# A change to a kernel

A Trainium2 kernel in raw Bass. Each change is traced through the code before it is run; then its result is given, and at the end why.

## The inputs

From the reference program:

~~~python
D_MODEL = 1024
BATCH = 1
SEQ = 512
DEPTH = 1
HEAD_DIM = 64
LRU_WIDTH = D_MODEL // 2
LRU_BLOCKS = 8
LRU_BLOCK_DIM = LRU_WIDTH // LRU_BLOCKS
CONV_WIDTH = 4
LRU_C = 8.0
NSA_HEADS = D_MODEL // 128
NSA_KV_HEADS = 2
NSA_GROUP = NSA_HEADS // NSA_KV_HEADS
NSA_WIDTH = NSA_HEADS * HEAD_DIM
NSA_KV_WIDTH = NSA_KV_HEADS * HEAD_DIM
CMP_LEN = 32
CMP_STRIDE = 16
SLC_LEN = 64
N_SELECT = 16
WINDOW = 512
SLC_Q_CHUNK = 32
FOX_HEADS = D_MODEL // 128
FOX_WIDTH = FOX_HEADS * HEAD_DIM
Q_BLOCK = 128
D_MIX = LRU_WIDTH + NSA_WIDTH + FOX_WIDTH
IN_SPLITS = (LRU_WIDTH, LRU_WIDTH,
             NSA_WIDTH, NSA_KV_WIDTH, NSA_KV_WIDTH, NSA_KV_WIDTH, NSA_KV_WIDTH, NSA_KV_WIDTH, NSA_KV_WIDTH,
             3 * NSA_HEADS, NSA_WIDTH,
             FOX_WIDTH, FOX_WIDTH, FOX_WIDTH, FOX_HEADS, FOX_WIDTH)
D_IN = sum(IN_SPLITS)
IN_OFFSETS = tuple(int(o) for o in np.cumsum(IN_SPLITS)[:-1])
NORM_EPS = 1e-6
NEG_INF = -1e30
FORCE_SCORE = 1e9
def setup_inputs(seed: int = 0) -> dict:
    key = jax.random.key(seed)
    ks = jax.random.split(key, 22)
    f32 = jnp.float32
    def nrm(k, shape, scale):
        return jax.random.normal(k, shape, f32) * scale
    L = DEPTH
    a0 = jax.random.uniform(ks[10], (L, LRU_WIDTH), f32, 0.9, 0.999)
    return {
        'x': nrm(ks[0], (BATCH, SEQ, D_MODEL), 1.0),
        'norm_g': 1.0 + nrm(ks[1], (L, D_MODEL), 0.1),
        'w_in': nrm(ks[2], (L, D_MODEL, D_IN), D_MODEL ** -0.5),
        'w_out': nrm(ks[3], (L, D_MIX, D_MODEL), D_MIX ** -0.5),
        'conv_w': nrm(ks[4], (L, CONV_WIDTH, LRU_WIDTH), CONV_WIDTH ** -0.5),
        'conv_b': nrm(ks[5], (L, LRU_WIDTH), 0.02),
        'lru_wa': nrm(ks[6], (L, LRU_BLOCKS, LRU_BLOCK_DIM, LRU_BLOCK_DIM), LRU_BLOCK_DIM ** -0.5),
        'lru_ba': nrm(ks[7], (L, LRU_WIDTH), 0.1),
        'lru_wx': nrm(ks[8], (L, LRU_BLOCKS, LRU_BLOCK_DIM, LRU_BLOCK_DIM), LRU_BLOCK_DIM ** -0.5),
        'lru_bx': nrm(ks[9], (L, LRU_WIDTH), 0.1),
        'lru_lambda': jnp.log(a0) - jnp.log1p(-a0),
        'nsa_q_g': 1.0 + nrm(ks[11], (L, HEAD_DIM), 0.1),
        'nsa_k_g': 1.0 + nrm(ks[12], (L, 3, HEAD_DIM), 0.1),
        'cmp_pe_k': nrm(ks[13], (L, CMP_LEN, HEAD_DIM), 0.1),
        'cmp_pe_v': nrm(ks[14], (L, CMP_LEN, HEAD_DIM), 0.1),
        'cmp_wk': nrm(ks[15], (L, CMP_LEN, HEAD_DIM, HEAD_DIM), (CMP_LEN * HEAD_DIM) ** -0.5),
        'cmp_wv': nrm(ks[16], (L, CMP_LEN, HEAD_DIM, HEAD_DIM), (CMP_LEN * HEAD_DIM) ** -0.5),
        'nsa_gate_b': nrm(ks[17], (L, 3 * NSA_HEADS), 0.1),
        'fox_q_g': 1.0 + nrm(ks[18], (L, HEAD_DIM), 0.1),
        'fox_k_g': 1.0 + nrm(ks[19], (L, HEAD_DIM), 0.1),
        'fox_f_b': 2.0 + nrm(ks[20], (L, FOX_HEADS), 0.5),
    }
def setup_inputs(seed=0):
    import zlib
    import numpy as np
    out = dict(_drawn_inputs(seed))
    spreads = {}
    factors = {'conv_b': 3.551,
     'lru_ba': 8.0,
     'lru_bx': 8.0,
     'nsa_q_g': 8.0,
     'nsa_k_g': 8.0,
     'cmp_pe_k': 8.0,
     'cmp_pe_v': 3.499,
     'nsa_gate_b': 8.0,
     'fox_q_g': 5.491,
     'fox_k_g': 5.369}
    for name, (base, spread) in spreads.items():
        noise = np.random.default_rng([zlib.crc32(name.encode()), seed]).standard_normal(out[name].shape)
        drawn = base * np.exp(spread * noise) if base else spread * noise
        out[name] = jnp.asarray(drawn.astype(out[name].dtype))
    for name, factor in factors.items():
        out[name] = (out[name] * factor).astype(out[name].dtype)
    return out
~~~

## The kernel

This version passes the check below. Parts that the changes do not touch are left out, as marked.

~~~python
from contextlib import ExitStack
import numpy as np
import concourse.bass as bass
from concourse import mybir
F32 = mybir.dt.float32
F32R = mybir.dt.float32r
BF16 = mybir.dt.bfloat16
ACT = mybir.ActivationFunctionType
ALU = mybir.AluOpType
AX = mybir.AxisListType
P = 128
SEQ, D = 512, 1024
HD = 64
KT = D // P
NT = SEQ // P
LRU_T = 512 // P
HEADS = 8
KVH = 2
GROUP = HEADS // KVH
CMP_LEN, CMP_STRIDE = 32, 16
N_CMP = (SEQ - CMP_LEN) // CMP_STRIDE + 1
CMP_PAD = 32
CONV = 4
D_MIX = 1536
ET = D_MIX // P
EPS = 1e-6
NEG = -1e30
CHUNKS = ([("u", j) for j in range(4)] + [("fg", 0), ("kc", 0), ("vc", 0), ("ks", 0), ("kw", 0)]
# ... lines 29 to 31 left out
N_IN = len(CHUNKS)
N_STREAM = N_IN + ET
AT = {x: c for c, x in enumerate(CHUNKS)}
NORMED = [c for c, (kind, _) in enumerate(CHUNKS) if kind in ("ks", "kw", "nq", "fq", "fk")]
TOKEN_MAJOR = ("vn", "vf")
NSA_END = AT["zl", 3] + 1
FOX_END = AT["zn", 3] + 1
RAW, HL = 3, 4
AHEAD = 3
T_LAG, V_LAG = 5, 7
VISITS = {0: (0,), 3: tuple(range(1, NT))}
TILES = (1, 2, 0, 0, 3, 1, 2, 3)
S_RING, P_RING, M_RING, R_RING = 4, 6, 8, 4
KEYS = 3 * P
PT_W = (NT - 1) * KEYS + NT * P
MIDDLE = 3
COLS = {"u": 0, "zl": 512, "nq": 1024, "kc": 1536, "vc": 1664, "ks": 1792, "vs": 1920, "kw": 2048, "vw": 2176,
        "gl": 2304, "zn": 2328, "fq": 2840, "fk": 3352, "vf": 3864, "fl": 4376, "zf": 4384}
CH = {}
# ... lines 51 to 54 left out
    CH[_n] = _at
    _at += _w
CH_W = _at
IDENT, BLOCK, CAUSAL, CMPMASK, CONST_W = 0, P, 2 * P, 3 * P, 3 * P + NT * CMP_PAD
FIRST_Z = AT["zn", 0]
TAIL_AT = (AT["vc", 0], AT["vc", 0], AT["ks", 0], AT["ks", 0], AT["kw", 0], AT["nq", 0], AT["vn", 0], AT["vn", 0])
OUT_ORDER = (2, 1, 0, 3)
STACK_LAG = 6
POOL_SQUARES = (1, 3, 5)
VECTOR_SQUARES = tuple(k for k in range(KT) if k not in POOL_SQUARES)
GAIN = {"ks": "ks_g", "kw": "kw_g", "nq": "nq_g", "fq": "fq_g", "fk": "fk_g"}
def program(nc, xT, x_tok, w_in, w_out, chan, const, lru_w, cmp_w, out):
    ctx = ExitStack()
    with ctx:
        def sem(name):
            return ctx.enter_context(nc.semaphore(name))
        def sb(name, shape, dt=F32, where=ctx):
            return where.enter_context(nc.sbuf_tensor(name, shape, dt))
# ... lines 73 to 76 left out
        chn = sb("chn", [P, CH_W])
# ... lines 78 to 100 left out
        k_cmp = sb("k_cmp", [HD, KVH, CMP_PAD])
        k_cmp_sq = sb("k_cmp_sq", [HD, KVH, CMP_PAD])
        k_cmp_y = sb("k_cmp_y", [HD, KVH, CMP_PAD])
        k_cmp_w = sb("k_cmp_w", [HD, KVH, CMP_PAD])
        v_nsa = sb("v_nsa", [P, NT, 2 * KVH * HD])
        o_nsa = sb("o_nsa", [P, HEADS // 2, SEQ])
        k_cmp_parts = sb("k_cmp_parts", [P, KVH, 2, CMP_PAD], F32R)
        k_cmp_h, k_cmp_l = k_cmp_parts[:, :, 0, :], k_cmp_parts[:, :, 1, :]
        v_cmp = sb("v_cmp", [HD, KVH, CMP_PAD])
        v_blocks = sb("v_blocks", [P, KVH, GROUP * HD])
        cmp_stat = sb("cmp_stat", [P, 3, HEADS])
        with ExitStack() as v:
            xh = sb("xh", [P, KT, SEQ], F32R, v)
            xl = sb("xl", [P, KT, SEQ], F32R, v)
            with ExitStack() as m:
                q_nsa = sb("q_nsa", [P, HEADS, SEQ], F32R, m)
                kh_nsa = sb("kh_nsa", [P, 2 * KVH, SEQ], F32R, m)
                kl_nsa = sb("kl_nsa", [P, 2 * KVH, SEQ], F32R, m)
                cmp_w_sb = sb("cmp_w_sb", [P, 2, CMP_LEN // 2, HD], F32, m)
                kv_cm = sb("kv_cm", [P, 2, SEQ], F32, m)
                kv_pair = sb("kv_pair", [P, KVH, SEQ], F32, m)
                kv_pe = sb("kv_pe", [P, 2, KVH, SEQ // 16, 8], F32, m)
                with ExitStack() as w:
                    x_raw = sb("x_raw", [P, KT, SEQ], F32, w)
                with ExitStack() as w:
                    u_pad = sb("u_pad", [P, LRU_T, SEQ + CONV - 1], F32, w)
                    xc = sb("xc", [P, LRU_T, SEQ], F32, w)
                    tau = sb("tau", [P, LRU_T, SEQ], F32, w)
                    ig = sb("ig", [P, LRU_T, SEQ], F32, w)
                    lru_w_sb = sb("lru_w_sb", [P, 2, LRU_T, P], F32, w)
                with ExitStack() as w:
                    v_fox = sb("v_fox", [P, NT, HEADS * HD], F32, w)
                    o_fox = sb("o_fox", [P, HEADS // 2, SEQ], F32, w)
                    probs = sb("probs", [P, P_RING - 2, SEQ], F32, w)
                    pT = sb("pT", [P, 2, 2, PT_W], F32, w)
            with ExitStack() as m:
                q_fox = sb("q_fox", [P, HEADS, SEQ], F32R, m)
# ... lines 138 to 145 left out
        bank = [ctx.enter_context(nc.psum_tensor(f"bank{i}", [P, SEQ], F32)) for i in range(8)]
        PROJ = (bank[6], bank[0], bank[1])
        AUX_A, AUX_B, MEAN = bank[2], bank[3], bank[4]
        NORM_W = bank[5]
        SCORE = (bank[4], bank[5], bank[6], bank[0])
        PT = (bank[7], bank[1])
        PTB = len(PT)
        OUT = (bank[2], bank[3])
        x_loaded = [sem(f"x_loaded{k}") for k in range(KT)]
        const_loaded, chan_loaded = sem("const_loaded"), sem("chan_loaded")
# ... lines 156 to 167 left out
        zl_sig, zl_done, sel_ready = sem("zl_sig"), sem("zl_done"), sem("sel_ready")
        ones_ready = sem("ones_ready")
        lru_sqrt, lru_seed = sem("lru_sqrt"), sem("lru_seed")
        lru_ix, lru_ixs, lru_h = sem("lru_ix"), sem("lru_ixs"), sem("lru_h")
        fg_act, gates_T, gates_ready, c_ready = sem("fg_act"), sem("gates_T"), sem("gates_ready"), sem("c_ready")
        kv_shifted = [sem("kv_shifted_k"), sem("kv_shifted_v")]
        kv_pe_ready, cmp_prod = sem("kv_pe_ready"), sem("cmp_prod")
        cmp_evac, cmp_sq, cmp_mean, cmp_std = sem("cmp_evac"), sem("cmp_sq"), sem("cmp_mean"), sem("cmp_std")
        k_cmp_n, k_cmp_hr, k_cmp_ready = sem("k_cmp_n"), sem("k_cmp_hr"), sem("k_cmp_ready")
        v_cmp_T, v_cmp_ready = sem("v_cmp_T"), sem("v_cmp_ready")
        sq_ready, norm_mean, norm_seed = sem("sq_ready"), sem("norm_mean"), sem("norm_seed")
        normed, h_ready, l_ready, stacked = sem("normed"), sem("h_ready"), sem("l_ready"), sem("stacked")
        cmp_s, cmp_shift, cmp_exp, cmp_p = sem("cmp_s"), sem("cmp_shift"), sem("cmp_exp"), sem("cmp_p")
# ... lines 181 to 188 left out
        def chain(eng, name):
            s, n = sem(name), [0]
            def link(ins):
                n[0] += 1
                ins.then_inc(s, 1)
                eng().wait_ge(s, n[0])
            return link
        def proj_units(c):
            return sum(1 if k not in TOKEN_MAJOR else NT if j % 2 == 0 else 0 for k, j in CHUNKS[:c])
        def proj_bank(unit):
            first = max(proj_units(c) for c in (0, NSA_END, FOX_END) if proj_units(c) <= unit)
            return PROJ[(unit - first) % len(PROJ)]
        def wait_bank(eng, unit):
            if unit >= len(PROJ):
                eng.wait_ge(proj_read, unit - len(PROJ) + 1)
        def nth_normed(c):
            return NORMED.index(c)
        def stack_copies(c):
            return sum(0 if CHUNKS[x][0] in ("nq", "fq") else 4 for x in NORMED[:c])
        def pool_square(k):
            return (sq, work, std)[POOL_SQUARES.index(k)][:, :]
        def half_of(s):
            return slice(s * HD, (s + 1) * HD)
        def key_planes(c, s):
            kind, j = CHUNKS[c]
            if kind == "fk":
                return kh_fox[:, 2 * j + s, :], kl_fox[:, 2 * j + s, :]
            k = s + (KVH if kind == "kw" else 0)
            return kh_nsa[:, k, :], kl_nsa[:, k, :]
        def operand_parts(c, s):
            kind, j = CHUNKS[c]
            own, other = half_of(s), half_of(1 - s)
            if kind in ("nq", "fq"):
                q = (q_nsa if kind == "nq" else q_fox)[:, 2 * j + s, :]
                return q[own, :], q[other, :]
            return tuple(plane[own, :] for plane in key_planes(c, s))
        def wait_slot(eng, c):
            k = c - HL
            if k >= N_IN:
                eng.wait_ge(w_used, k - N_IN + 1)
            elif k >= 0:
                eng.wait_ge(proj_done, proj_units(k + 1))
        pairs = [("nsa", i, b) for i in range(HEADS // 2) for b in (1, 2)] + [("fox", i, 0) for i in range(HEADS // 2)]
        PAIR_UNITS = 2 * NT
        NSA_UNITS, UNITS = HEADS * PAIR_UNITS, len(pairs) * PAIR_UNITS
        def unit(u):
            w, r = divmod(u, PAIR_UNITS)
            group, i, b = pairs[w]
            return group, 2 * i + r % 2, b, TILES[r]
        def scores_of(u):
            group, h, b, _ = unit(u)
            if group == "nsa":
                k = 2 * (b - 1) + h // GROUP
                return q_nsa[:, h, :], kh_nsa[:, k, :], kl_nsa[:, k, :]
            return q_fox[:, h, :], kh_fox[:, h, :], kl_fox[:, h, :]
        def values_of(w, side):
            group, i, b = pairs[w]
            h = 2 * i + side
            if group == "nsa":
                k = 2 * (b - 1) + h // GROUP
                return v_nsa[:, :, k * HD:(k + 1) * HD]
            return v_fox[:, :, h * HD:(h + 1) * HD]
        def out_of(w):
            group, i, _ = pairs[w]
            return i + (HEADS // 2 if group == "fox" else 0)
        def by_token(ap):
            return ap.rearrange("p (t q) -> p t q", t=NT)
        def older_outputs(i):
            return (2 * (i - 4), 2 * (i - 4) + 1)
        def split_outputs(e):
            order = [x for i in range(4, 8) for x in older_outputs(i) + ((LRU_T + i - 1,) if i > 4 else ())]
            return (order + [LRU_T + 7]).index(e) + 1
        def z_raw(i):
            return qr[:, i % 2, :] if i < 4 else probs[:, i - 4, :]
        def z_gated(i):
            return sq[:, :] if i < 4 else pT[:, (i - 4) // 2, i % 2, 0:SEQ]
        def output_tile(e):
            if e < LRU_T:
                return lambda y: y[:, e, :], y_lru[:, e, :]
            i = e - LRU_T
            return lambda y: y[:, e, :], o_nsa[:, i, :]
        def copied_by_act(u):
            return unit(u)[3] >= NT - 2
        def wait_pT(eng, u):
            if copied_by_act(u):
                eng.wait_ge(pT_act, sum(copied_by_act(x) for x in range(u + 1)))
            else:
                eng.wait_ge(pT_dve, sum(not copied_by_act(x) for x in range(u + 1)))
        def wait_pT_buffer(eng, u):
            w = u // PAIR_UNITS
            if w >= 2:
                eng.wait_ge(av_done, NT * (w - 1))
        def probs_of(u, a, b):
            slot = u % P_RING
            spare = {P_RING - 2: work, P_RING - 1: std}
            return spare[slot][:, a:b] if slot in spare else probs[:, slot, a:b]
        def pT_of(u):
            t = unit(u)[3]
            return pT[:, u // PAIR_UNITS % 2, u % 2, t * KEYS:t * KEYS + (t + 1) * P]
        def steps(first, last):
            return [(s, (lambda u: u if first <= u < last else None)) for s in range(first, last + V_LAG + PAIR_UNITS)]
        def values_step(first, last, s):
            w, r = divmod(s - V_LAG - PAIR_UNITS, PAIR_UNITS)
            return (w, VISITS[r]) if r in VISITS and first <= w * PAIR_UNITS < last else None
        block = ctx.enter_context(nc.Block())
        @block.sync
        def _(sp):
            def load_w(c):
                if c >= N_STREAM:
                    return
                if c >= RAW:
                    sp.wait_ge(wl_ready, c - RAW + 1)
                src = w_in[c] if c < N_IN else w_out[c - N_IN]
                sp.dma_start(raw[:, c % RAW, :], src).then_inc(raw_loaded[c % RAW], 16)
            def stack(c):
                n = nth_normed(c)
                sp.wait_ge(h_ready, 2 * n + 2)
                sp.wait_ge(l_ready, n + 1)
                for s in range(2):
                    own, other = half_of(s), half_of(1 - s)
                    for plane in key_planes(c, s):
                        sp.dma_start(plane[other, :].bitcast(F32), plane[own, :].bitcast(F32)).then_inc(stacked, 16)
            def pair_up(i):
                sp.wait_ge(proj_read, proj_units(AT["kc" if i == 0 else "vc", 0]) + 1)
                if i == 1:
                    sp.wait_ge(kv_pe_ready, 1)
                for g in range(KVH):
                    half = slice(g * HD, (g + 1) * HD)
                    sp.dma_start(kv_pair[0:HD, g, :], kv_cm[half, i, :]).then_inc(kv_shifted[i], 16)
                    sp.dma_start(kv_pair[HD:P, g, 0:SEQ - 1], kv_cm[half, i, 1:SEQ]).then_inc(kv_shifted[i], 16)
            for k in range(KT):
                sp.dma_start(x_raw[:, k, :], xT[:, k, :]).then_inc(x_loaded[k], 16)
                if k == 0:
                    sp.dma_start(chn[:, :], chan).then_inc(chan_loaded, 16)
                if k == KT // 2 - 1:
                    load_w(0)
            load_w(1)
            load_w(2)
            sp.dma_start(cst[:, :], const).then_inc(const_loaded, 16)
            sp.dma_start(cmp_w_sb[:, :, :, :], cmp_w).then_inc(cmp_w_loaded, 16)
            load_w(3)
            sp.wait_ge(xl_ready, KT)
            sp.wait_ge(x_sq, len(VECTOR_SQUARES))
            sp.wait_ge(x_sq_pool, len(POOL_SQUARES))
            sp.dma_start(lru_w_sb[:, :, :, :], lru_w).then_inc(lru_w_loaded, 16)
            for c in range(4, N_STREAM + 6):
                load_w(c)
                k = c - 5
                if 0 <= k < N_IN:
                    if CHUNKS[k][0] in ("kc", "vc"):
                        pair_up(0 if CHUNKS[k][0] == "kc" else 1)
                k = c - STACK_LAG
                if 0 <= k < N_IN and CHUNKS[k][0] in ("ks", "kw", "fk"):
                    stack(k)
                if c == N_IN + 4:
                    sp.wait_ge(proj_done, proj_units(N_IN))
                    sp.dma_start(x_res[:, :, :], x_tok).then_inc(res_loaded, 16)
            for n, t in enumerate(OUT_ORDER):
                for half in range(2):
                    cols = slice(half * 512, (half + 1) * 512)
                    sp.wait_ge(out_ready, 2 * n + half + 1)
                    sp.dma_start(out[t * P:(t + 1) * P, cols], y_out[:, t, cols]).then_inc(stored, 16)
            sp.wait_ge(stored, 16 * 2 * NT)
        @block.gpsimd
        def _(pool):
            nc.gpsimd.memset(ones, 1.0).then_inc(ones_ready, 1)
            nc.gpsimd.memset(eps1[:, :], EPS)
            nc.gpsimd.memset(half_eps[:, 0:1], -0.5 * EPS)
            nc.gpsimd.memset(half_eps[:, 1:2], -32 * EPS)
            nc.gpsimd.memset(eps64[:, :], 64 * EPS)
            nc.gpsimd.memset(one1[:, :], 1.0)
            nc.gpsimd.memset(c_parts[:, :], 0.0)
            nc.gpsimd.memset(k_cmp[:, :, :], 0.0)
            nc.gpsimd.memset(mask_row[:, 0:SEQ - P], 0.0)
            nc.gpsimd.memset(v_cmp[:, :, :], 0.0)
            nc.gpsimd.memset(v_blocks[:, :, :], 0.0).then_inc(small_consts, 1)
            for k in POOL_SQUARES:
                pool.wait_ge(x_loaded[k], 16)
                nc.gpsimd.tensor_tensor(pool_square(k), x_raw[:, k, :], x_raw[:, k, :], ALU.mult).then_inc(x_sq_pool, 1)
            def scale_probs(first, last):
                for u in range(first, last):
                    group, h, b, t = unit(u)
                    q, n = u // 2, (t + 1) * P
                    pool.wait_ge(rcp_ready, q + 1)
                    p = probs_of(u, 0, n)
                    gate = gates[:, t, 3 * h + b:3 * h + b + 1] if group == "nsa" else one1[:, :]
                    nc.gpsimd.tensor_scalar(p, p, rcp[:, q % R_RING, u % 2:u % 2 + 1], gate,
                                            ALU.mult, ALU.mult).then_inc(p_scaled, 1)
            pool.wait_ge(small_consts, 1)
            for c in range(N_STREAM):
                if c == NSA_END + AHEAD:
                    pool.wait_ge(gates_ready, 1)
                    scale_probs(0, NSA_UNITS)
                if c == FOX_END + AHEAD:
                    scale_probs(NSA_UNITS, UNITS)
                j = c - AHEAD - 1
                if 0 <= j < LRU_T:
                    pool.wait_ge(lru_sig, 2 * j + 2)
                    nc.gpsimd.tensor_tensor(ig[:, j, :], ig[:, j, :], xc[:, j, :], ALU.mult).then_inc(lru_ix, 1)
                j = c - AHEAD - 1 - LRU_T
                if 0 <= j < LRU_T:
                    pool.wait_ge(lru_sqrt, j + 1)
                    pool.wait_ge(lru_ix, j + 1)
                    nc.gpsimd.tensor_tensor(ig[:, j, :], ig[:, j, :], u_pad[:, j, 0:SEQ],
                                            ALU.mult).then_inc(lru_ixs, 1)
        @block.scalar
        def _(act):
            link = chain(lambda: act, "act_chain")
            def split(c):
                if c >= N_STREAM:
                    return
                act.wait_ge(raw_loaded[c % RAW], 16 * (c // RAW + 1))
                wait_slot(act, c)
                act.activation(wh[:, c % HL, :], raw[:, c % RAW, :], ACT.Copy).then_inc(wh_ready, 1)
            def ch(name, j=0):
                return chn[:, CH[name] + j:CH[name] + j + 1]
            def rsqrt_seed(x, scale, y, y2, w, rows=P):
                big = scale != 1.0
                link(act.activation(y, x, ACT.Ln, bias=(eps64 if big else eps1)[0:rows, :], scale=scale))
                link(act.activation(y, y, ACT.Exp, scale=-0.5))
                act.activation(y2, y, ACT.Square)
                return act.activation(w, x, ACT.Identity, bias=half_eps[0:rows, int(big):int(big) + 1],
                                      scale=-0.5 * scale)
# ... lines 412 to 428 left out
            def after(c):
                kind, j = CHUNKS[c]
                if kind == "u":
# ... lines 432 to 434 left out
                    act.activation(tau[:, j, :], AUX_A[:, :], ACT.Sigmoid, bias=ch("ba", j)).then_inc(lru_sig, 1)
                    act.activation(ig[:, j, :], AUX_B[:, :], ACT.Sigmoid, bias=ch("bx", j)).then_inc(lru_sig, 1)
                    act.wait_ge(lru_sig, 2 * j + 2)
                    act.activation(tau[:, j, :], tau[:, j, :], ACT.Tanh,
# ... lines 439 to 444 left out
            def norm_seeds(c):
                kind = CHUNKS[c][0]
                if c in NORMED:
                    n = nth_normed(c)
                    act.wait_ge(norm_mean, n + 1)
                    eighth = kind in ("nq", "fq")
                    if n >= 1:
                        act.wait_ge(normed, n)
                    rsqrt_seed(MEAN[:, :], 64.0 if eighth else 1.0, std[:, :], work[:, :],
                               NORM_W[:, :]).then_inc(norm_seed, 1)
            def norm_high(c):
                kind, j = CHUNKS[c]
                if c in NORMED:
                    n = nth_normed(c)
                    act.wait_ge(normed, n + 1)
                    if kind == "fq" and j == 0:
                        act.wait_ge(s_ready, NSA_UNITS)
                    for s in range(2):
                        high, _ = operand_parts(c, s)
                        act.activation(high, qr[half_of(s), n % 2, :], ACT.Copy).then_inc(h_ready, 1)
            def read_tokens(c, first, last):
                kind, j = CHUNKS[c]
                if kind not in TOKEN_MAJOR or j % 2:
                    return
                for t in range(first, last):
                    unit = proj_units(c) + t
                    if t == 0:
                        act.wait_ge(proj_read, unit)
                        act.wait_ge(rcol_ready, 1)
                    act.wait_ge(proj_done, unit + 1)
                    dst = v_nsa[:, t, :] if kind == "vn" else v_fox[:, t, j * P:(j + 2) * P]
                    act.activation(dst, proj_bank(unit)[:, 0:2 * P], ACT.Copy,
                                   scale=rstd_col[:, t:t + 1]).then_inc(proj_read, 1)
            def z_gate(c):
                i = c - FIRST_Z
                act.wait_ge(proj_read, proj_units(c) + 1)
                if 1 <= i < 4:
                    act.wait_ge(y_ready, i)
                if i == 4:
                    act.wait_ge(av_done, NT * len(pairs))
                act.activation(z_gated(i), z_raw(i), ACT.Sigmoid).then_inc(z_sig, 1)
            def older_high(i):
                for e in older_outputs(i):
                    dst, src = output_tile(e)
                    act.activation(dst(yh), src, ACT.Copy).then_inc(yh_ready, 1)
            def fox_high(i):
                act.wait_ge(y_ready, i + 1)
                act.activation(yh[:, LRU_T + i, :], z_raw(i), ACT.Copy).then_inc(yh_ready, 1)
            def unit_exp(u):
                t, q = unit(u)[3], u // 2
# ... lines 495 to 505 left out
            def attention(first, last):
                for s, inside in steps(first, last):
                    u = inside(s - T_LAG)
                    if u is not None and copied_by_act(u):
                        act.wait_ge(pT_ready, u + 1)
                        wait_pT_buffer(act, u)
                        act.activation(pT_of(u), PT[u % PTB][:, 0:(unit(u)[3] + 1) * P], ACT.Copy).then_inc(pT_act, 1)
                    if inside(s) is not None:
                        unit_exp(s)
            act.preload_act_table_set("natural_log_exp_and_others")
            act.wait_ge(chan_loaded, 16)
            act.wait_ge(small_consts, 1)
            lam = chn[:, CH["lam"]:CH["lam"] + LRU_T]
# ... lines 519 to 521 left out
            for k in range(KT):
                act.wait_ge(x_loaded[k], 16)
                act.activation(xh[:, k, :], x_raw[:, k, :], ACT.Copy, scale=ch("norm_g", k)).then_inc(xh_ready, 1)
                if k == KT // 2:
                    split(0)
# ... lines 527 to 530 left out
            for c in range(NSA_END):
                if CHUNKS[c][0] == "zl":
                    t = CHUNKS[c][1]
                    p = qr[:, t % 2, 0:HEADS * CMP_PAD]
                    act.wait_ge(cmp_shift, t + 1)
                    act.activation(p, p, ACT.Exp).then_inc(cmp_exp, 1)
                if c >= 1:
                    norm_seeds(c - 1)
                split(c + AHEAD)
                before(c)
                read_tokens(c, 0, MIDDLE)
                if c >= 1:
                    after(c - 1)
# ... lines 544 to 557 left out
                if c == AT["nq", 0]:
                    act.wait_ge(cmp_evac, 1)
                    act.activation(k_cmp_sq[:, :, :], k_cmp[:, :, :], ACT.Square).then_inc(cmp_sq, 1)
                if c == AT["nq", 2]:
                    act.wait_ge(cmp_mean, 1)
# ... lines 563 to 594 left out
        def _(dve):
            link = chain(lambda: dve, "dve_chain")
            def ch(name, j=0):
                return chn[:, CH[name] + j:CH[name] + j + 1]
# ... lines 599 to 643 left out
            def split_low(c):
                if c >= N_STREAM:
                    return
                dve.wait_ge(wh_ready, c + 1)
                dve.tensor_tensor(wl[:, c % HL, :], raw[:, c % RAW, :], wh[:, c % HL, :].bitcast(F32),
                                  ALU.subtract).then_inc(wl_ready, 1)
            def lru_output(j):
                dve.wait_ge(zl_sig, j + 1)
                dve.tensor_tensor(y_lru[:, j, :], y_lru[:, j, :], sq[:, :], ALU.mult).then_inc(zl_done, 1)
                dve.wait_ge(zl_done, j + 1)
                dve.wait_ge(lru_h, j + 1)
                link(dve.tensor_tensor(y_lru[:, j, :], y_lru[:, j, :], u_pad[:, j, 0:SEQ], ALU.mult))
# ... lines 656 to 669 left out
            def log_sigmoid():
                f = qr[0:HEADS, 0, :]
                dve.wait_ge(fg_act, 2)
                link(dve.tensor_scalar(f, f, ch("fg_b")[0:HEADS], 0.0, ALU.add, ALU.min))
                link(dve.tensor_tensor(log_f, f, sq[0:HEADS, :], ALU.subtract))
# ... lines 675 to 687 left out
            def branch_gates():
                dve.wait_ge(gates_T, 1)
                dve.tensor_copy(gates[:, :, :], AUX_A[:, 0:NT * 64].rearrange("p (t c) -> p t c", t=NT)
                                [:, :, 32:32 + 3 * HEADS]).then_inc(gates_ready, 1)
            def lru_tail(j, half):
                t, h, g, d = tau[:, j, :], u_pad[:, j, 0:SEQ], ig[:, j, :], xc[:, j, :]
                if half == 0:
                    dve.wait_ge(lru_seed, j + 1)
                    dve.wait_ge(lru_ixs, j + 1)
                    link(dve.scalar_tensor_tensor(h, t, 1.0, d, ALU.add, ALU.mult))
                    link(dve.scalar_tensor_tensor(d, h, 2.0, d, ALU.subtract, ALU.mult))
                    return
                link(dve.scalar_tensor_tensor(t, t, 1.0, d, ALU.subtract, ALU.mult))
                link(dve.scalar_tensor_tensor(g, g, -1.0, d, ALU.mult, ALU.mult))
                dve.tensor_tensor_scan(h, t, g, 0.0, ALU.mult, ALU.add).then_inc(lru_h, 1)
            def pair_pe(i):
                dve.wait_ge(kv_shifted[i], 64)
                if i == 1:
                    dve.wait_ge(cmp_prod, 1)
                pairs = kv_pair[:, :, :].rearrange("p g (n j two) -> p g n j two", j=8, two=2)
                for part in range(2):
                    o = CH["pe_k" if i == 0 else "pe_v"] + 8 * part
                    for g in range(KVH):
                        pe_row = chn[:, o:o + 8].unsqueeze(1).broadcast_to([P, SEQ // 16, 8])
                        ins = dve.tensor_tensor(kv_pe[:, part, g, :, :], pairs[:, g, :, :, 0], pe_row, ALU.add)
                ins.then_inc(kv_pe_ready, 1)
            def cmp_out(i):
                dve.wait_ge(cmp_prod, i + 1)
                dve.wait_ge(small_consts, 1)
                src = (AUX_A if i == 0 else AUX_B)[0:HD, 0:KVH * CMP_PAD].rearrange("p (g n) -> p g n", g=KVH)
                dve.tensor_copy((k_cmp if i == 0 else v_cmp)[:, :, 0:N_CMP], src[:, :, 0:N_CMP]).then_inc(cmp_evac, 1)
            def cmp_norm():
                dve.wait_ge(cmp_std, 1)
                kc, ks, ky, kw = (x[:, :, :].rearrange("p g n -> p (g n)") for x in (k_cmp, k_cmp_sq, k_cmp_y, k_cmp_w))
                link(dve.tensor_tensor(ks, ks, kw, ALU.mult))
                link(dve.scalar_tensor_tensor(ky, ks, 1.5, ky, ALU.add, ALU.mult))
                dve.scalar_tensor_tensor(kc, kc, ch("kcmp_g")[0:HD], ky, ALU.mult, ALU.mult).then_inc(k_cmp_n, 1)
                dve.wait_ge(k_cmp_hr, 2)
                for half in (slice(0, HD), slice(HD, P)):
                    dve.tensor_tensor(k_cmp_l[half], k_cmp[:, :, :], k_cmp_h[0:HD].bitcast(F32),
                                      ALU.subtract).then_inc(k_cmp_ready, 1)
            def cmp_values():
                dve.wait_ge(v_cmp_T, 1)
                for g in range(KVH):
                    for r in range(GROUP):
                        dve.tensor_copy(v_blocks[32 * r:32 * r + 32, g, r * HD:(r + 1) * HD],
                                        AUX_B[0:CMP_PAD, g * HD:(g + 1) * HD]).then_inc(v_cmp_ready, 1)
            def cmp_probs(t):
                s4 = SCORE[t % 2][:, 0:2 * HEADS * CMP_PAD].rearrange("p (h i n) -> p h i n", h=HEADS, i=2)
# ... lines 737 to 761 left out
            def cmp_transposed(t):
                dve.wait_ge(cmp_pT, t + 1)
                if t == 0:
                    dve.wait_ge(normed, 6)
                if t >= 1:
                    dve.wait_ge(cmp_o, t)
                dve.tensor_copy(std[:, 0:2 * P], PT[0][:, 0:2 * P]).then_inc(cmp_pT_sb, 1)
            def cmp_out_read(t):
                dve.wait_ge(cmp_o, t + 1)
                dve.tensor_copy(o_nsa[:, :, t * P:(t + 1) * P],
                                OUT[t % 2][:, :].rearrange("p (i q) -> p i q", i=HEADS // 2)).then_inc(cmp_o_read, 1)
            def z_times_o(c):
                i = c - FIRST_Z
                z = z_raw(i)
                dve.wait_ge(pair_done, i + 1)
                dve.wait_ge(z_sig, i + 1)
                link(dve.tensor_tensor(z, z, z_gated(i), ALU.mult))
                if i < 4:
                    dve.tensor_tensor(o_nsa[:, i, :], z, o_nsa[:, i, :], ALU.mult).then_inc(y_ready, 1)
                else:
                    dve.tensor_tensor(z, z, o_fox[:, i - 4, :], ALU.mult).then_inc(y_ready, 1)
            def older_low(i):
                for e in older_outputs(i):
                    dst, src = output_tile(e)
                    dve.wait_ge(yh_ready, split_outputs(e))
                    dve.tensor_tensor(dst(yl), src, dst(yh).bitcast(F32), ALU.subtract).then_inc(yl_ready, 1)
            def fox_low(i):
                dve.wait_ge(yh_ready, split_outputs(LRU_T + i))
                dve.tensor_tensor(yl[:, LRU_T + i, :], z_raw(i), yh[:, LRU_T + i, :].bitcast(F32),
                                  ALU.subtract).then_inc(yl_ready, 1)
            def finish_pair(w):
                group, i, b = pairs[w]
                if b == 1:
                    return
                dve.wait_ge(av_done, NT * (w + 1))
                o = OUT[out_of(w) % 2][:, :]
                if group == "nsa":
                    if i == 0:
                        dve.wait_ge(cmp_o_read, NT)
                    dve.tensor_tensor(o_nsa[:, i, :], o, o_nsa[:, i, :], ALU.add).then_inc(pair_done, 1)
                else:
                    dve.tensor_copy(o_fox[:, i, :], o).then_inc(pair_done, 1)
# ... lines 804 to 856 left out
            link(dve.tensor_tensor(sel, sel, cst[0:96, IDENT + 64:IDENT + 64 + HEADS], ALU.add))
            dve.tensor_copy(head_sel[:, :, :], sel.unsqueeze(2).broadcast_to([96, HEADS, P])).then_inc(sel_ready, 1)
            dve.wait_ge(lam_act, 1)
            lam = chn[:, CH["lam"]:CH["lam"] + LRU_T]
# ... lines 861 to 870 left out
            for c in range(NSA_END):
# ... lines 872 to 875 left out
                    dve.wait_ge(rstd_T, 1)
                    dve.tensor_copy(rstd_col[:, :], AUX_B[:, :].rearrange("p (t c) -> p t c", t=NT)[:, :, 0])\
                       .then_inc(rcol_ready, 1)
                if c == AT["vc", 0]:
                    branch_gates()
                    log_sigmoid()
                if c == AT["ks", 0]:
                    pair_pe(0)
                if c == AT["nq", 0]:
                    cmp_out(0)
                    pair_pe(1)
                if c == AT["nq", 2]:
                    cmp_out(1)
                if c == AT["vn", 0]:
                    cmp_values()
                if c >= 1:
                    after(c - 1)
# ... lines 893 to 932 left out
        def _(pe):
            def project(c):
# ... lines 935 to 960 left out
                for k in range(KT):
# ... lines 962 to 970 left out
                    mm = pe.matmul(dst, lo, xh[:, k, :], start=False, stop=(k == KT - 1))
                mm.then_inc(proj_done, 1)
            def head_mean(c):
                n = nth_normed(c)
                pe.wait_ge(sq_ready, n + 1)
                if n >= 1:
                    pe.wait_ge(norm_seed, n)
                pe.matmul(MEAN[:, :], block_mean, sq[:, :], start=True, stop=True).then_inc(norm_mean, 1)
            def gates_of(j):
                pe.wait_ge(conv_done, j + 1)
                if j >= 1:
                    pe.wait_ge(lru_sig, 2 * j)
                if j == 0:
                    pe.wait_ge(lru_w_loaded, 16)
                pe.matmul(AUX_A[:, :], lru_w_sb[:, 0, j, :], xc[:, j, :], start=True, stop=True)
                pe.matmul(AUX_B[:, :], lru_w_sb[:, 1, j, :], xc[:, j, :], start=True, stop=True)\
                    .then_inc(lru_gates, 1)
            def compress(i):
                pe.wait_ge(kv_pe_ready, i + 1)
                pe.wait_ge(cmp_w_loaded, 16)
                dst = (AUX_A if i == 0 else AUX_B)[0:HD, 0:KVH * CMP_PAD].rearrange("p (g n) -> p g n", g=KVH)
                for j in range(CMP_LEN // 2):
                    part = j // 8
                    mm = pe.matmul(dst[:, :, 0:N_CMP], cmp_w_sb[:, i, j, :],
                                   kv_pe[:, part, :, part:part + N_CMP, j % 8],
                                   start=(j == 0), stop=(j == CMP_LEN // 2 - 1))
                mm.then_inc(cmp_prod, 1)
            def cmp_scores(t):
                if t == 0:
                    pe.wait_ge(k_cmp_ready, 2)
                    pe.wait_ge(l_ready, 6)
                    pe.wait_ge(stacked, 16 * stack_copies(6))
                    pe.wait_ge(normed, 6)
                if t >= 2:
                    pe.wait_ge(cmp_shift, t - 1)
                for h in range(HEADS):
                    dst = SCORE[t % 2][:, 2 * h * CMP_PAD:2 * (h + 1) * CMP_PAD].rearrange("p (i n) -> p i n", i=2)
                    mm = pe.matmul(dst, q_nsa[:, h, t * P:(t + 1) * P], k_cmp_parts[:, h // GROUP, :, :],
                                   start=True, stop=True)
                mm.then_inc(cmp_s, 1)
            def cmp_transpose(t):
                pe.wait_ge(cmp_p, t + 1)
                if t >= 1:
                    pe.wait_ge(cmp_pT_sb, t)
                for g in range(KVH):
                    mm = pe.transpose(PT[0][:, g * P:(g + 1) * P], qr[:, t % 2, g * P:(g + 1) * P], ident)
                mm.then_inc(cmp_pT, 1)
            def cmp_values(t):
                pe.wait_ge(cmp_pT_sb, t + 1)
                if t == 0:
                    pe.wait_ge(v_cmp_ready, KVH * GROUP)
                if t >= 2:
                    pe.wait_ge(cmp_o_read, t - 1)
                for i in range(HEADS // 2):
                    g, r = divmod(i, GROUP // 2)
                    mm = pe.matmul(OUT[t % 2][:, i * P:(i + 1) * P], v_blocks[:, g, r * P:(r + 1) * P],
                                   std[:, g * P:(g + 1) * P], start=True, stop=True)
                mm.then_inc(cmp_o, 1)
# ... lines 1029 to 1045 left out
            def unit_transpose(u):
                pe.wait_ge(p_scaled, u + 1)
                if u >= PTB:
                    wait_pT(pe, u - PTB)
                for j in range(unit(u)[3] + 1):
                    cols = slice(j * P, (j + 1) * P)
                    mm = pe.transpose(PT[u % PTB][:, cols], probs_of(u, j * P, (j + 1) * P), ident)
                mm.then_inc(pT_ready, 1)
# ... lines 1054 to 1170 left out
def pack(x, norm_g, w_in, w_out, conv_w, conv_b, lru_wa, lru_ba, lru_wx, lru_bx, lru_lambda, nsa_q_g, nsa_k_g,
# ... lines 1172 to 1184 left out
    def put(name, a):
        a = np.asarray(a)
        chan[0:a.shape[0], CH[name]:CH[name] + a.shape[1]] = a
# ... lines 1188 to 1197 left out
        put(name, a[0].reshape(CMP_LEN // 2, 2, HD).transpose(1, 2, 0).reshape(P, CMP_LEN // 2))
    lru = np.zeros((P, 2, LRU_T, P), f)
    for i, a in enumerate((lru_wa[0], lru_wx[0])):
        for b in range(2 * LRU_T):
            r = (b % 2) * HD
            lru[r:r + HD, i, b // 2, r:r + HD] = a[b]
    cmp = np.stack([a[0].reshape(CMP_LEN // 2, 2, HD, HD).transpose(1, 2, 0, 3).reshape(P, CMP_LEN // 2, HD)
                    for a in (cmp_wk, cmp_wv)], axis=1)
    return {
        "xT": x[0].T.reshape(KT, P, SEQ).transpose(1, 0, 2),
        "x_tok": x[0].reshape(NT, P, D).transpose(1, 0, 2),
        "w_in": chunks.reshape(N_IN, P, D),
        "w_out": w_out[0].reshape(ET, P, D),
        "chan": chan, "const": constants(), "lru_w": lru, "cmp_w": cmp,
    }
def constants():
    c = np.zeros((P, CONST_W), np.float32)
    i = np.arange(P)
    c[:, IDENT:IDENT + P] = np.eye(P)
    c[:, BLOCK:BLOCK + P] = (i[:, None] // HD == i[None, :] // HD) / HD
    c[:, CAUSAL:CAUSAL + P] = np.where(i[None, :] > i[:, None], NEG, 0.0)
    n = np.arange(CMP_PAD)
    for t in range(NT):
        seen = (n[None, :] * CMP_STRIDE + CMP_LEN - 1 <= (t * P + i)[:, None]) & (n[None, :] < N_CMP)
        c[:, CMPMASK + t * CMP_PAD:CMPMASK + (t + 1) * CMP_PAD] = np.where(seen, 0.0, NEG)
    return c
def kernel(**inputs):
# ... lines 1225 to 1228 left out
    for name, a in pack(**{k: np.asarray(v) for k, v in inputs.items()}).items():
        a = np.ascontiguousarray(a)
        arrays[f"in_{name}"] = a
        args.append(nc.dram_tensor(f"in_{name}", a.shape, mybir.dt.from_np(a.dtype), kind="ExternalInput").ap())
    y = nc.dram_tensor("out_y", (SEQ, D), F32, kind="ExternalOutput").ap()
# ... lines 1234 to 1237 left out
~~~

## The check

Each version is built for the chip and then run in the instruction-level simulator with its race detector on. The run must end, and the outputs must be finite and agree with the reference within bounds. A version can fail by a data race, a semaphore race, a deadlock, NaN or inf, wrong values, a read of memory that it has not written, or a refusal by the build. The simulator fills memory that was never written with NaN and refuses most reads of bytes that still belong to an earlier tile.

## Change 1, to the kernel above

~~~diff
--- before.py
+++ after.py
@@ -104,6 +104,8 @@
         k_cmp_w = sb("k_cmp_w", [HD, KVH, CMP_PAD])
         v_nsa = sb("v_nsa", [P, NT, 2 * KVH * HD])
         o_nsa = sb("o_nsa", [P, HEADS // 2, SEQ])
+        cmp_late = sb("cmp_late", [HD, KVH + 1, CMP_PAD])
+        cmp_pe = sb("cmp_pe", [HD, 2])
         k_cmp_parts = sb("k_cmp_parts", [P, KVH, 2, CMP_PAD], F32R)
         k_cmp_h, k_cmp_l = k_cmp_parts[:, :, 0, :], k_cmp_parts[:, :, 1, :]
         v_cmp = sb("v_cmp", [HD, KVH, CMP_PAD])
@@ -116,10 +118,8 @@
                 q_nsa = sb("q_nsa", [P, HEADS, SEQ], F32R, m)
                 kh_nsa = sb("kh_nsa", [P, 2 * KVH, SEQ], F32R, m)
                 kl_nsa = sb("kl_nsa", [P, 2 * KVH, SEQ], F32R, m)
-                cmp_w_sb = sb("cmp_w_sb", [P, 2, CMP_LEN // 2, HD], F32, m)
+                cmp_w_sb = sb("cmp_w_sb", [P, 2, CMP_STRIDE // 2, 2 * HD], F32, m)
                 kv_cm = sb("kv_cm", [P, 2, SEQ], F32, m)
-                kv_pair = sb("kv_pair", [P, KVH, SEQ], F32, m)
-                kv_pe = sb("kv_pe", [P, 2, KVH, SEQ // 16, 8], F32, m)
                 with ExitStack() as w:
                     x_raw = sb("x_raw", [P, KT, SEQ], F32, w)
                 with ExitStack() as w:
@@ -128,6 +128,7 @@
                     tau = sb("tau", [P, LRU_T, SEQ], F32, w)
                     ig = sb("ig", [P, LRU_T, SEQ], F32, w)
                     lru_w_sb = sb("lru_w_sb", [P, 2, LRU_T, P], F32, w)
+                    kv_pair = sb("kv_pair", [P, 2, KVH + 1, SEQ], F32, w)
                 with ExitStack() as w:
                     v_fox = sb("v_fox", [P, NT, HEADS * HD], F32, w)
                     o_fox = sb("o_fox", [P, HEADS // 2, SEQ], F32, w)
@@ -171,7 +172,7 @@
         lru_ix, lru_ixs, lru_h = sem("lru_ix"), sem("lru_ixs"), sem("lru_h")
         fg_act, gates_T, gates_ready, c_ready = sem("fg_act"), sem("gates_T"), sem("gates_ready"), sem("c_ready")
         kv_shifted = [sem("kv_shifted_k"), sem("kv_shifted_v")]
-        kv_pe_ready, cmp_prod = sem("kv_pe_ready"), sem("cmp_prod")
+        pe_placed, cmp_prod, cmp_moved = sem("pe_placed"), sem("cmp_prod"), sem("cmp_moved")
         cmp_evac, cmp_sq, cmp_mean, cmp_std = sem("cmp_evac"), sem("cmp_sq"), sem("cmp_mean"), sem("cmp_std")
         k_cmp_n, k_cmp_hr, k_cmp_ready = sem("k_cmp_n"), sem("k_cmp_hr"), sem("k_cmp_ready")
         v_cmp_T, v_cmp_ready = sem("v_cmp_T"), sem("v_cmp_ready")
@@ -290,6 +291,8 @@
         def values_step(first, last, s):
             w, r = divmod(s - V_LAG - PAIR_UNITS, PAIR_UNITS)
             return (w, VISITS[r]) if r in VISITS and first <= w * PAIR_UNITS < last else None
+        def half_windows(i):
+            return (AUX_A if i == 0 else AUX_B)[:, 0:(KVH + 1) * CMP_PAD].rearrange("p (g n) -> p g n", g=KVH + 1)
         block = ctx.enter_context(nc.Block())
         @block.sync
         def _(sp):
@@ -310,12 +313,10 @@
                         sp.dma_start(plane[other, :].bitcast(F32), plane[own, :].bitcast(F32)).then_inc(stacked, 16)
             def pair_up(i):
                 sp.wait_ge(proj_read, proj_units(AT["kc" if i == 0 else "vc", 0]) + 1)
-                if i == 1:
-                    sp.wait_ge(kv_pe_ready, 1)
                 for g in range(KVH):
                     half = slice(g * HD, (g + 1) * HD)
-                    sp.dma_start(kv_pair[0:HD, g, :], kv_cm[half, i, :]).then_inc(kv_shifted[i], 16)
-                    sp.dma_start(kv_pair[HD:P, g, 0:SEQ - 1], kv_cm[half, i, 1:SEQ]).then_inc(kv_shifted[i], 16)
+                    sp.dma_start(kv_pair[0:HD, i, g, :], kv_cm[half, i, :]).then_inc(kv_shifted[i], 16)
+                    sp.dma_start(kv_pair[HD:P, i, g, 0:SEQ - 1], kv_cm[half, i, 1:SEQ]).then_inc(kv_shifted[i], 16)
             for k in range(KT):
                 sp.dma_start(x_raw[:, k, :], xT[:, k, :]).then_inc(x_loaded[k], 16)
                 if k == 0:
@@ -365,6 +366,12 @@
             for k in POOL_SQUARES:
                 pool.wait_ge(x_loaded[k], 16)
                 nc.gpsimd.tensor_tensor(pool_square(k), x_raw[:, k, :], x_raw[:, k, :], ALU.mult).then_inc(x_sq_pool, 1)
+            nc.gpsimd.memset(kv_pair[:, :, KVH, :], 0.0).then_inc(pe_placed, 1)
+            pool.wait_ge(pe_placed, 1)
+            pool.wait_ge(chan_loaded, 16)
+            for i, name in enumerate(("pe_k", "pe_v")):
+                nc.gpsimd.tensor_copy(kv_pair[:, i, KVH, 0:CMP_LEN:2],
+                                      chn[:, CH[name]:CH[name] + CMP_LEN // 2]).then_inc(pe_placed, 1)
             def scale_probs(first, last):
                 for u in range(first, last):
                     group, h, b, t = unit(u)
@@ -462,6 +469,11 @@
                     for s in range(2):
                         high, _ = operand_parts(c, s)
                         act.activation(high, qr[half_of(s), n % 2, :], ACT.Copy).then_inc(h_ready, 1)
+            def cmp_move(i):
+                act.wait_ge(cmp_prod, i + 1)
+                if i == 1:
+                    act.wait_ge(cmp_evac, 1)
+                act.activation(cmp_late[:, :, :], half_windows(i)[HD:P], ACT.Copy).then_inc(cmp_moved, 1)
             def read_tokens(c, first, last):
                 kind, j = CHUNKS[c]
                 if kind not in TOKEN_MAJOR or j % 2:
@@ -534,6 +546,10 @@
                     p = qr[:, t % 2, 0:HEADS * CMP_PAD]
                     act.wait_ge(cmp_shift, t + 1)
                     act.activation(p, p, ACT.Exp).then_inc(cmp_exp, 1)
+                if c == AT["nq", 0]:
+                    cmp_move(0)
+                if c == AT["nq", 2]:
+                    cmp_move(1)
                 if c >= 1:
                     norm_seeds(c - 1)
                 split(c + AHEAD)
@@ -700,22 +716,13 @@
                 link(dve.scalar_tensor_tensor(t, t, 1.0, d, ALU.subtract, ALU.mult))
                 link(dve.scalar_tensor_tensor(g, g, -1.0, d, ALU.mult, ALU.mult))
                 dve.tensor_tensor_scan(h, t, g, 0.0, ALU.mult, ALU.add).then_inc(lru_h, 1)
-            def pair_pe(i):
-                dve.wait_ge(kv_shifted[i], 64)
-                if i == 1:
-                    dve.wait_ge(cmp_prod, 1)
-                pairs = kv_pair[:, :, :].rearrange("p g (n j two) -> p g n j two", j=8, two=2)
-                for part in range(2):
-                    o = CH["pe_k" if i == 0 else "pe_v"] + 8 * part
-                    for g in range(KVH):
-                        pe_row = chn[:, o:o + 8].unsqueeze(1).broadcast_to([P, SEQ // 16, 8])
-                        ins = dve.tensor_tensor(kv_pe[:, part, g, :, :], pairs[:, g, :, :, 0], pe_row, ALU.add)
-                ins.then_inc(kv_pe_ready, 1)
             def cmp_out(i):
-                dve.wait_ge(cmp_prod, i + 1)
+                dve.wait_ge(cmp_moved, i + 1)
                 dve.wait_ge(small_consts, 1)
-                src = (AUX_A if i == 0 else AUX_B)[0:HD, 0:KVH * CMP_PAD].rearrange("p (g n) -> p g n", g=KVH)
-                dve.tensor_copy((k_cmp if i == 0 else v_cmp)[:, :, 0:N_CMP], src[:, :, 0:N_CMP]).then_inc(cmp_evac, 1)
+                early, late, pe_sum = half_windows(i)[0:HD], cmp_late[:, :, :], cmp_pe[:, i:i + 1]
+                link(dve.tensor_tensor(pe_sum, early[:, KVH, 0:1], late[:, KVH, 1:2], ALU.add))
+                dve.scalar_tensor_tensor((k_cmp if i == 0 else v_cmp)[:, :, 0:N_CMP], early[:, 0:KVH, 0:N_CMP], pe_sum,
+                                         late[:, 0:KVH, 1:N_CMP + 1], ALU.add, ALU.add).then_inc(cmp_evac, 1)
             def cmp_norm():
                 dve.wait_ge(cmp_std, 1)
                 kc, ks, ky, kw = (x[:, :, :].rearrange("p g n -> p (g n)") for x in (k_cmp, k_cmp_sq, k_cmp_y, k_cmp_w))
@@ -879,11 +886,8 @@
                 if c == AT["vc", 0]:
                     branch_gates()
                     log_sigmoid()
-                if c == AT["ks", 0]:
-                    pair_pe(0)
                 if c == AT["nq", 0]:
                     cmp_out(0)
-                    pair_pe(1)
                 if c == AT["nq", 2]:
                     cmp_out(1)
                 if c == AT["vn", 0]:
@@ -986,14 +990,12 @@
                 pe.matmul(AUX_B[:, :], lru_w_sb[:, 1, j, :], xc[:, j, :], start=True, stop=True)\
                     .then_inc(lru_gates, 1)
             def compress(i):
-                pe.wait_ge(kv_pe_ready, i + 1)
+                pe.wait_ge(kv_shifted[i], 64)
+                pe.wait_ge(pe_placed, 3)
                 pe.wait_ge(cmp_w_loaded, 16)
-                dst = (AUX_A if i == 0 else AUX_B)[0:HD, 0:KVH * CMP_PAD].rearrange("p (g n) -> p g n", g=KVH)
-                for j in range(CMP_LEN // 2):
-                    part = j // 8
-                    mm = pe.matmul(dst[:, :, 0:N_CMP], cmp_w_sb[:, i, j, :],
-                                   kv_pe[:, part, :, part:part + N_CMP, j % 8],
-                                   start=(j == 0), stop=(j == CMP_LEN // 2 - 1))
+                for j in range(CMP_STRIDE // 2):
+                    mm = pe.matmul(half_windows(i), cmp_w_sb[:, i, j, :], kv_pair[:, i, :, 2 * j::CMP_STRIDE],
+                                   start=(j == 0), stop=(j == CMP_STRIDE // 2 - 1))
                 mm.then_inc(cmp_prod, 1)
             def cmp_scores(t):
                 if t == 0:
@@ -1201,8 +1203,8 @@
         for b in range(2 * LRU_T):
             r = (b % 2) * HD
             lru[r:r + HD, i, b // 2, r:r + HD] = a[b]
-    cmp = np.stack([a[0].reshape(CMP_LEN // 2, 2, HD, HD).transpose(1, 2, 0, 3).reshape(P, CMP_LEN // 2, HD)
-                    for a in (cmp_wk, cmp_wv)], axis=1)
+    cmp = np.stack([a[0].reshape(2, CMP_STRIDE // 2, 2, HD, HD).transpose(2, 3, 1, 0, 4)
+                    .reshape(P, CMP_STRIDE // 2, 2 * HD) for a in (cmp_wk, cmp_wv)], axis=1)
     return {
         "xT": x[0].T.reshape(KT, P, SEQ).transpose(1, 0, 2),
         "x_tok": x[0].reshape(NT, P, D).transpose(1, 0, 2),
~~~

### Trace

1. Hunks in order.
 - Adds `cmp_late` [64,3,32] (384 B) and `cmp_pe` [64,2].
 - `cmp_w_sb` keeps 8192 B in a new shape; `kv_pair` (4096 B) and `kv_pe` (4096 B) leave scope `m`.
 - `kv_pair` [P,2,3,512] (12288 B) joins the LRU scope `w`.
 - `kv_pe_ready` goes; `pe_placed` and `cmp_moved` come.
 - `half_windows(i)` views 96 columns of AUX_A or AUX_B on all partitions.
 - `pair_up` loses a wait and indexes plane `i`.
 - Pool zeroes plane `KVH` and places PE rows.
 - ACT gains `cmp_move` at ("nq",0) and ("nq",2).
 - DVE loses `pair_pe`; `cmp_out` adds two halves.
 - PE `compress` runs 8 matmuls; the packing of `cmp` is changed to match.

2. Arithmetic. A window n is 32 tokens, that is early half at 16n and late half at 16(n+1). `kv_pair[:, i, :, 2 * j::CMP_STRIDE]` gives 32 columns per plane, first index 2j, last 2j+496, at most 510. Column 511 of partitions 64..127 in the planes g = 0 and 1, never written, is not read. The packed weight has halves in columns 0:64 and 64:128, so early sums land on partitions 0..63 and late sums on 64..127. `late[:, 0:KVH, 1:N_CMP + 1]` with N_CMP=31 reads n=1..31, in range. The plane `KVH` holds row j at 2j: n=0 gives rows 0..7 for the early half, n=1 gives rows 8..15 for the late half, which is what `pe_sum` adds. The values agree.

3. Operands. Each matmul writes 3*32=96 fp32 columns in one bank. ACT reads PSUM 64..127 and writes SBUF 0..63. Both DVE instructions take one tensor input from PSUM; `pe_sum` is a [64,1] pointer scalar in SBUF starting in quadrant 0, like `late`. The PSUM page's limit of one PSUM tensor input is met.

4. Waits. `pe_placed` counts memset 1, then two copies, total 3; Pool waits for 1 between memset and copies, and `compress` waits for 3. No other instruction increments it, so no partial count stands for the copies. `kv_shifted[i]` gets 4 DMAs of 16, and `compress` waits for the full 64. `cmp_move(1)` reuses `cmp_late` after `cmp_evac` 1, so the DVE read of the first contents is over. `cmp_out` waits for `cmp_moved`, which follows `cmp_prod`, so ACT and DVE do not touch the bank together there. The wait taken from `pair_up` guarded one shared plane; the planes are now separate.

5. Cycle question: can ACT stop at `cmp_move(0)` before PE can reach `compress(0)`? SP issues `pair_up(0)` at c = kc+5 after `load_w`, needing `wl_ready` kc+3. ACT has split up to ("nq",0)+2 by then, and `proj_read` for kc comes earlier. The call site of `compress` is left out, but nothing printed closes a cycle.

6. Where does `kv_pair` lie in `w`? u_pad 8240, xc, tau and ig 8192 each, lru_w_sb 4096: start about 36,900, end about 49,200. The third scope is 8192*3+26624=51200, so the maximum does not grow. `x_raw` covers only 0..16384, so early Pool writes miss it. `pT` covers 24576..51200 and overlaps `kv_pair`, but its writers wait on `pT_ready`, from PE transposes after `compress` on the same PE, whose matmuls complete in program order by the Trainium skill's TensorE page. That alias is ordered.

7. What does the removal from `m` do to addresses? Before: q_nsa 16384, kh_nsa 8192, kl_nsa 8192, cmp_w_sb 8192, kv_cm 4096, kv_pair 4096, kv_pe 4096 = 53248, then `w`. After: 45056, then `w`. So `w` moves down 8192 bytes and `v_fox` is now at 45056..53248 relative to `m`.

8. The later scope `with ExitStack() as m:` starts at the same base with `q_fox`, 16384 B. `key_planes` indexes `kh_fox[:, 2 * j + s, :]` and `kl_fox` for j=0..3, thus eight planes of 2048 B, 16384 B each. Their declarations are in the left-out lines 138 to 145 or 78 to 100. At the outermost level another 32768 B would stand beside xh and xl 32768, old `m` 53248, `w` 51200, raw 12288, wh and wl 32768, o_nsa 8192, v_nsa 4096 and more: over 227328 B, against about 208 KiB usable by the SBUF page. So they share the region with `q_fox`, and the three occupy 0..49152.

9. Before, 49152 stayed below 53248, so the Fox operands lay over q_nsa, kh_nsa, kl_nsa, cmp_w_sb, kv_cm and kv_pair, all dead by then, and missed `v_fox`. After, 45056..49152 is shared by the last two planes of that group and `v_fox[:, 0:2, :]`. If `kl_fox` comes last, plane 6 is exactly `v_fox[:, 0, :]` and plane 7 is `v_fox[:, 1, :]`.

10. Are both live together? `scores_of` reads `kl_fox[:, h, :]` for h=6,7 in the Fox units, and `values_of` reads `v_fox[:, :, h * HD:...]` for every Fox pair. Both must be valid through that attention, so this is not a dead alias. One overwrites the other on every schedule.

11. Race or only wrong values? ACT `read_tokens` writes `v_fox[:, t, j * P:(j + 2) * P]` after waits on `proj_read`, `rcol_ready` and `proj_done`. SP `stack` moves the planes by `dma_start(plane[other, :]...)`, incrementing `stacked`. No printed wait in `read_tokens` names `stacked` or `l_ready`, so the plane DMA's read and write and the ACT write of the same bytes have no order printed between them. By the DMA page only the completion semaphore says that the data landed. The order of fk and vf chunks is in left-out lines 29 to 31; if every vf read precedes `norm_high` of the last fk, the accesses may come out ordered and the symptom is finite wrong values instead.

12. Weighing: the new compression is sound in arithmetic, waits and operands. The fault forecast is the shifted `w` scope putting `v_fox` under the last Fox key planes. A data race between the stacking DMA and the ACT write ranks first, wrong values second. The remaining doubt is the undisplayed declaration of the Fox planes.

Verdict before the run: it fails with a data race (chance of passing: 24 in 100).

### Result

The version read memory that it had not written, or went out of bounds.

~~~text
RuntimeError: Attempt to read data for sbuf tensor v_fox (id: 56) accessed memory that's potentially conflicting with
  - kl_fox (line 72, 
~~~

## Trying a fix

Steps 7 to 10 found it: the message's `v_fox` read conflicts with `kl_fox`; the text after its line 72 is cut. The repair must keep `v_fox` beyond byte 49152. Moving the 4096-byte `lru_w_sb` from `w` into `m` lifts 45056 exactly there, without filler.

~~~diff
--- before.py
+++ after.py
@@ -121,4 +121,5 @@
                 cmp_w_sb = sb("cmp_w_sb", [P, 2, CMP_STRIDE // 2, 2 * HD], F32, m)
                 kv_cm = sb("kv_cm", [P, 2, SEQ], F32, m)
+                lru_w_sb = sb("lru_w_sb", [P, 2, LRU_T, P], F32, m)
                 with ExitStack() as w:
                     x_raw = sb("x_raw", [P, KT, SEQ], F32, w)
@@ -128,5 +129,4 @@
                     tau = sb("tau", [P, LRU_T, SEQ], F32, w)
                     ig = sb("ig", [P, LRU_T, SEQ], F32, w)
-                    lru_w_sb = sb("lru_w_sb", [P, 2, LRU_T, P], F32, w)
                     kv_pair = sb("kv_pair", [P, 2, KVH + 1, SEQ], F32, w)
                 with ExitStack() as w:
~~~

The Fox operands likely end at 49152, where `v_fox` now starts. The peak of `m` plus `w` is 100352 bytes, below the original 104448. `lru_w_sb` now likely lies under the last planes of `kl_fox`, but the `u` matmuls read it long before the Fox keys. `kv_pair` shifts within `w` and still misses `x_raw`. The remaining risk is a left-out tensor reaching beyond 49152, or a second fault hidden so far; passing is likelier than not. Chance of passing: 84 in 100.

The patched version passed the check.

The run confirms that starting the third `w` at 49152 removes the conflict; the patched version was not run on a chip. The patch cures the fault and keeps the new compression whole, with no added wait. It gives up the 4096-byte gap that 53248 left. The end at 49152 is inferred, because the declarations of `kh_fox` and `kl_fox` are left out. The failing run fits it, since `kl_fox` reached the bytes of a `v_fox` that began at 45056, and so does the pass with `v_fox` at 49152. No printed place needs the same mend.

## Why change 1 failed

The deciding rule comes from the code: two buffers in use together need disjoint bytes. Before the change, the length of the earlier `m`, 53248 B, protected these lines: the third `w` began 4096 B past the likely end of the Fox operands, and nothing else printed kept the groups apart.

A chip would be harmed: `scores_of` and `values_of` read both tensors in the same Fox attention, so one has lost its data.

The trace in hindsight. Steps 7 to 10 reached the cause and their numbers recount correctly. Step 11 went wrong. It asked "Race or only wrong values?" and so left out a third outcome printed in the check: the simulator "refuses most reads of bytes that still belong to an earlier tile". With two buffers sharing bytes and both read in Fox attention, that refusal was the direct forecast. Which of the two writers comes last need not be known for it, if they are ordered.

The race was inferred from waits that `read_tokens` does not print, while `before`, parts of `after` and part of the chunk order are left out, so it was not established; no run shows one. In the patched version those bytes no longer overlap. Step 12 then ranked the race first on that basis.

Steps 2 to 5 on the new compression are consistent with the patched version, which keeps it unchanged. So is step 6: `kv_pair` moves down to about 32,800..45,100 within `w` but still lies under `pT`, and the check reported no fault there.

To carry over. When buffers move between nested allocation scopes, recompute the start of every later sibling and compare it with the end of any other group reusing the same base. If two buffers in use together overlap and their writes are ordered, expect the checker's refusal of a conflicting read; if they are not ordered, a race may be reported first.
